# A change to a kernel

A Trainium2 kernel in raw Bass. Each change is traced through the code before it is run; then its result is given, and at the end why.

## The inputs

From the reference program:

~~~python
D_MODEL = 1024
BATCH = 1
SEQ = 512
DEPTH = 1
DEC_BATCH = 1
DEC_SEQ = 32
PAST_LEN = 1024
CHUNK = 64
N_META = 16
CONV_CH = 512
CONV_WIDTH = 31
SB_HEADS = 8
SB_HEAD_DIM = 64
SB_WIDTH = SB_HEADS * SB_HEAD_DIM
MIX_WIDTH = CONV_CH + SB_WIDTH
IN_WIDTH = 2 * CONV_CH + 3 * SB_WIDTH
Q_BLOCK = 128
N_GROUPS = 4
EXPERTS_PER_GROUP = 8
N_EXPERTS = N_GROUPS * EXPERTS_PER_GROUP
TOP_K = 2
D_EXPERT = 256
EPS = 1e-6
kernel_name = 'hymba_conformer_stickbreak_hmoe_stream'
_drawn_inputs = setup_inputs
def setup_inputs(seed: int = 0) -> dict:
    key = jax.random.key(seed)
    ks = jax.random.split(key, 24)
    f32 = jnp.float32
    nrm = lambda k, shape, s: jax.random.normal(k, shape, f32) * s
    return {
        'x_prompt': nrm(ks[0], (BATCH, SEQ, D_MODEL), 1.0),
        'x_sample': nrm(ks[1], (DEC_BATCH, DEC_SEQ, D_MODEL), 1.0),
        'cache_k': nrm(ks[2], (DEPTH, DEC_BATCH, PAST_LEN, SB_HEADS, SB_HEAD_DIM), 1.0),
        'cache_v': nrm(ks[3], (DEPTH, DEC_BATCH, PAST_LEN, SB_HEADS, SB_HEAD_DIM), 1.0),
        'cache_conv': nrm(ks[4], (DEPTH, DEC_BATCH, CONV_WIDTH - 1, CONV_CH), 0.5),
        'meta_tokens': nrm(ks[5], (N_META, D_MODEL), 1.0),
        'g_mix': 1.0 + nrm(ks[6], (DEPTH, D_MODEL), 0.02),
        'w_in': nrm(ks[7], (DEPTH, D_MODEL, IN_WIDTH), D_MODEL ** -0.5),
        'conv_w': nrm(ks[8], (DEPTH, CONV_WIDTH, CONV_CH), CONV_WIDTH ** -0.5),
        'conv_b': nrm(ks[9], (DEPTH, CONV_CH), 0.02),
        'conv_ln_g': 1.0 + nrm(ks[10], (DEPTH, CONV_CH), 0.02),
        'conv_ln_b': nrm(ks[11], (DEPTH, CONV_CH), 0.02),
        'g_sb': 1.0 + nrm(ks[12], (DEPTH, SB_WIDTH), 0.02),
        'w_out': nrm(ks[13], (DEPTH, MIX_WIDTH, D_MODEL), MIX_WIDTH ** -0.5),
        'g_ffn': 1.0 + nrm(ks[14], (DEPTH, D_MODEL), 0.02),
        'w_router_group': nrm(ks[15], (DEPTH, D_MODEL, N_GROUPS), D_MODEL ** -0.5),
        'b_router_group': nrm(ks[16], (DEPTH, N_GROUPS), 0.01),
        'w_router_expert': nrm(ks[17], (DEPTH, D_MODEL, N_EXPERTS), D_MODEL ** -0.5),
        'b_router_expert': nrm(ks[18], (DEPTH, N_EXPERTS), 0.01),
        'w_expert_in': nrm(ks[19], (DEPTH, N_EXPERTS, D_MODEL, 2 * D_EXPERT), D_MODEL ** -0.5),
        'w_expert_out': nrm(ks[20], (DEPTH, N_EXPERTS, D_EXPERT, D_MODEL), D_EXPERT ** -0.5),
        'g_final': 1.0 + nrm(ks[21], (D_MODEL,), 0.02),
    }
def setup_inputs(seed=0):
    import zlib
    import numpy as np
    out = dict(_drawn_inputs(seed))
    spreads = {}
    factors = {'conv_ln_b': 3.663,
     'g_ffn': 2.726,
     'b_router_group': 8.0,
     'b_router_expert': 4.091,
     'g_final': 2.749}
    for name, (base, spread) in spreads.items():
        noise = np.random.default_rng([zlib.crc32(name.encode()), seed]).standard_normal(out[name].shape)
        drawn = base * np.exp(spread * noise) if base else spread * noise
        out[name] = __import__('jax').numpy.asarray(drawn.astype(out[name].dtype))
    for name, factor in factors.items():
        out[name] = (out[name] * factor).astype(out[name].dtype)
    return out
~~~

## The kernel

This version passes the check below. Parts that the changes do not touch are left out, as marked.

~~~python
from contextlib import ExitStack
import concourse.bass as bass
from concourse import mybir
ALU = mybir.AluOpType
ACT = mybir.ActivationFunctionType
AX = mybir.AxisListType
F32 = mybir.dt.float32
F32R = mybir.dt.float32r
BF16 = mybir.dt.bfloat16
I32 = mybir.dt.int32
U32 = mybir.dt.uint32
P = 128
# ... lines 13 to 15 left out
NI = CC // P
# ... lines 17 to 28 left out
EPS = 1e-6
NEG = -1.0e30
NG, EPG, NE, FE = 4, 8, 32, 256
TILE = 64
NTILE = COLS // TILE
BIGF = 65536.0
# ... lines 35 to 41 stand in the diff
LAG = 5
WSLOTS = 6
WARM = 12
HSLOTS = 3
MORE_TURNED, MORE_XT, MORE_GU, MORE_SIL, MORE_ACT, MORE_ACT_TURNED, MORE_ACT_T, MORE_ROWS, MORE_SCALED = range(1, 10)
MORE = MORE_SCALED
def build(nc, x_prompt, x_sample, cache_k, cache_v, cache_conv, meta, g_mix, w_in, conv_w, conv_b,
          ln_g, ln_b, g_sb, w_out, g_ffn, w_rg, b_rg, w_re, b_re, w_ei, w_eo, g_fin,
          y_p, y_s, nk_p, nv_p, ncv_p, nk_s, nv_s, ncv_s):
    with ExitStack() as ctx:
        def sb(name, shape, dt=F32):
            return ctx.enter_context(nc.sbuf_tensor(name, shape, dt))
        def sem(name):
            return ctx.enter_context(nc.semaphore(name))
        ps = ctx.enter_context(nc.psum_tensor("ps", [P, 8, 512], F32))
# ... lines 57 to 65 left out
        big = sb("big", [P, 4 * 6144])
# ... lines 67 to 73 left out
        ident = sb("ident", [P, P])
# ... lines 75 to 77 left out
        identb = sb("identb", [P, P], BF16)
# ... lines 79 to 85 left out
        eps = sb("eps", [P, 1])
# ... lines 87 to 92 left out
        ckt = cw[:, 0:4096].rearrange("p (i s) -> p i s", i=NI)
        cv = cw[:, 4096:8192].rearrange("p (b c) -> p b c", b=8)
        wout = cw[:, :].rearrange("p (k n) -> p k n", k=8)
        def part(lo, n):
            return big[:, lo:lo + n]
        win = [part(s * 1024, 1024).rearrange("p (k n) -> p k n", k=KD) for s in range(WSLOTS)]
        wv = part(6144, 4096).rearrange("p (k n) -> p k n", k=KD)
        ckraw = part(10240, 4096).rearrange("p (b c) -> p b c", b=8)
        conv = part(14336, 4 * (UW - HIST)).rearrange("p (i t) -> p i t", i=NI)
        yc = part(16704, NI * COLS).rearrange("p (i t) -> p i t", i=NI)
# ... lines 103 to 106 left out
        h1 = [part(21568 + 1024 * b, 1024) for b in range(2)]
        qpair = part(21568, 2 * NI * 64).rearrange("p (a i t) -> p a i t", a=2, i=NI)
        sgm = [part(23616, COLS), part(6144, COLS)]
        vecrow = part(24192, P)
        lnsq = lowf[:, 0:NI * COLS].rearrange("p (i t) -> p i t", i=NI)
        lnv = part(12288, COLS)
        lnt = part(12864, COLS)
        lnr = part(13440, COLS)
        convrow = part(10240, CC)
        histrow = part(10752, CC)
        sq1 = part(14336, D)
        def two(lo):
            return part(lo, 1024).rearrange("p (a t) -> p a t", a=2)
        za = [two(1024 * b) for b in range(2)]
        el = [two(2048 + 1024 * b) for b in range(3)]
        wt = [two(5120 + 1024 * b) for b in range(3)]
        cs = [two(8192 + 1024 * b) for b in range(2)]
        cs_few = [part(10240 + 256 * b, 256) for b in range(2)]
        osq = [part(19008 + 512 * b, 512) for b in range(2)]
        orn = [part(20032 + 512 * b, 512) for b in range(2)]
        orn2 = part(21056, 512)
        ot = part(21568, 256)
        otsq = part(21824, 256)
        headsum = part(24192, P)
        ko = [part(14336 + 512 * b, 512) for b in range(4)] + [part(22080, 512)]
        co = [part(22592, 512), part(23104, 512)]
# ... lines 133 to 136 left out
        slots = [part(6144 * q, 6144) for q in range(4)] + [lowf[:, 6144 * q:6144 * q + 6144] for q in range(2)]
# ... lines 138 to 186 left out
        y0 = [part(1024 * c, 1024) for c in range(NC)]
        y1 = [part(5120 + 1024 * c, 1024) for c in range(NC)]
        yo = [part(10240 + 1024 * c, 1024) for c in range(NC)]
        gfn = part(15360, 1024)
        sq3 = part(16384, 1024)
# ... lines 192 to 200 left out
        ck_loaded = sem("ck_loaded")
        cv_loaded = sem("cv_loaded")
        wout_loaded = sem("wout_loaded")
# ... lines 204 to 226 left out
        qk_done = sem("qk_done")
# ... lines 228 to 236 left out
        ckt_ready = [sem(f"ckt_ready{r}") for r in range(2)]
# ... lines 238 to 243 left out
        cs_ready = sem("cs_ready")
        zr_ready = sem("zr_ready")
        w_ready = sem("w_ready")
        av_done = sem("av_done")
        o_ready = sem("o_ready")
# ... lines 249 to 254 stand in the diff
        mixb_ready = sem("mixb_ready")
        ko_turned = sem("ko_turned")
        ko_ready = sem("ko_ready")
        ko_stored = sem("ko_stored")
        co_turned = sem("co_turned")
# ... lines 260 to 317 left out
        few, many = [], []
        for unit, (q0, p0, blocks) in enumerate([(S0, 32, 9), (512, 0, 5)]):
            for n in range(blocks):
                own = n == 0
                b = blocks - 1 - n
                st = dict(unit=unit, n=HEADS * 32, first=own, last=n == blocks - 1,
                          rows=(p0, p0 + 32) if own else (0, P), q0=q0, p0=p0, b=b, own=own)
                few.append(st)
        for i in range(NI):
            for b in range(3, -1, -1):
                many.append(dict(pair=i, b=b, n=512 - P * b, first=b == 3, last=b == 0, rows=(0, P)))
        for lst, bufs in ((few, cs_few), (many, cs)):
            for j, st in enumerate(lst):
                st.update(cs=bufs[j % 2], old=bufs[(j - 1) % 2], before=lst[j - 1] if j else None)
        steps, a, b = [], list(few), list(many)
# ... lines 333 to 337 left out
        for s, st in enumerate(steps):
            st["s"] = s
        sums = [sum(not st["last"] for st in steps[:s + 1]) for s in range(NS)]
        order = list(steps)
        order.insert(MEAN_AT, dict(ln="mean"))
        NQ = len(order)
        for q, st in enumerate(order):
# ... lines 345 to 352 stand in the diff
            if "pair" in st:
                return ps[:, st["bank"]:st["bank"] + 2, 0:st["n"]]
            return ps[st["rows"][0]:st["rows"][1], st["bank"], 0:st["n"]]
        def of_step(t, st):
            if "pair" in st:
                return t[:, :, 0:st["n"]]
            return t[st["rows"][0]:st["rows"][1], 0, 0:st["n"]]
# ... lines 360 to 374 left out
        def each_further_tile(eng, tile, before=lambda: None):
# ... lines 376 to 389 left out
        def _(sp):
# ... lines 391 to 417 left out
            for j, lo in enumerate(starts):
# ... lines 419 to 421 left out
                if j == WSLOTS:
                    sp.wait_ge(small_ready, 3)
                    sp.dma_start(ckraw, cache_k[0, 0].rearrange("(b p) h d -> p b (h d)", p=P)).then_inc(ck_loaded, 16)
# ... lines 425 to 432 left out
            sp.wait_ge(av_done, few[8]["s"] + 1)
            sp.dma_start(wout, w_out[0].rearrange("(k p) n -> p k n", p=P)).then_inc(wout_loaded, 16)
# ... lines 435 to 471 left out
            sp.wait_ge(mixb_ready, NC)
# ... lines 473 to 540 left out
        def _(pool):
# ... lines 542 to 584 left out
            for i in range(NI):
                pool.wait_ge(qk_done, 2 * i + 2)
# ... lines 587 to 590 left out
            pool.memset(headsum, 0.0).then_inc(pool_chain, 1)
            pool.wait_ge(pool_chain, 1)
            for r in (0, 64):
                pool.memset(headsum[r:r + 64, r:r + 64], -0.5 / HD).then_inc(pool_chain, 1)
            pool.wait_ge(pool_chain, 3)
            pool.memset(eps[:, :], EPS).then_inc(pool_chain, 1)
            for q in range(NQ):
                i = q - MEAN_AT + NI
                if 1 <= i < NI:
# ... lines 600 to 602 left out
                    pool.tensor_tensor(lnt, yc[:, 0, :] if i == 1 else lnt, yc[:, i, :], ALU.add).then_inc(ln_summed, 1)
                i = q - MEAN_AT - 1
                if 1 <= i < NI:
# ... lines 606 to 608 left out
                    pool.tensor_tensor(lnr, lnsq[:, 0, :] if i == 1 else lnr, lnsq[:, i, :], ALU.add).then_inc(ln_summed, 1)
# ... lines 610 to 620 left out
                new, old, own = st["cs"], st["old"], of_step(el[s % 3], st)
                if "pair" in st:
                    c0 = P * st["b"]
                    pool.wait_ge(el_ready, s + 1)
                    if st["first"]:
                        pool.tensor_copy(new[:, :, c0:c0 + P], own[:, :, 0:P]).then_inc(cs_ready, 1)
                    else:
                        pool.wait_ge(cs_ready, sums[st["before"]["s"]])
                        pool.tensor_copy(new[:, :, c0:c0 + P], own[:, :, 0:P])
                        pool.tensor_tensor(new[:, :, c0 + P:512], old[:, :, c0 + P:512], own[:, :, P:n],
                                           ALU.add).then_inc(cs_ready, 1)
                elif st["first"]:
                    pool.memset(new[:, 0:n], 0.0).then_inc(pool_chain, 1)
                    pool.wait_ge(el_ready, s + 1)
                    pool.wait_ge(pool_chain, 4 + st["unit"] + 1)
                    pool.tensor_copy(new[r0:r1, 0:n], own).then_inc(cs_ready, 1)
                else:
                    pool.wait_ge(el_ready, s + 1)
                    pool.wait_ge(cs_ready, sums[st["before"]["s"]])
                    pool.tensor_tensor(new[:, 0:n], old[:, 0:n], own, ALU.add).then_inc(cs_ready, 1)
# ... lines 641 to 752 left out
        def _(pe):
            pe.wait_ge(const_ready, N_CONST)
            pe.wait_ge(vec_loaded, 16 * 5)
            pe.transpose(ps[:, 7, 0:24], vecrow[0:24, :], ident[0:24, 0:24]).then_inc(small_turned, 1)
            def turn_input(c):
# ... lines 758 to 762 left out
                for k in range(KD):
                    mm = pe.transpose(pt[:, k, 0:w], h1[c % 2][0:w, P * k:P * k + P], ident[0:w, 0:w])
                mm.then_inc(h_turned, 1)
            def values(c):
# ... lines 767 to 770 left out
                for k in range(KD):
                    if c == 0 and k % 2 == 0:
                        pe.wait_ge(wv_loaded[k // 2], 16)
                    if w == P:
                        mm = pe.matmul(ps[0:w, 4 + c % 2, :], ht[:, k, P * c:P * c + w], wv[:, k, :],
                                       start=k == 0, stop=k == KD - 1)
                        continue
                    for n in range(2):
                        mm = pe.matmul(ps[w * n:w * n + w, 4 + n, 0:CC // 2], ht[:, k, P * c:P * c + w],
                                       wv[:, k, CC // 2 * n:CC // 2 * n + CC // 2], start=k == 0, stop=k == KD - 1,
                                       skip_group_check=True)
# ... lines 782 to 789 left out
            for i in range(NI):
                mm = pe.transpose(ps[:, 7, 31 * i:31 * i + 31], convrow[0:TAPS, P * i:P * i + P], ident[0:TAPS, 0:TAPS])
            mm.then_inc(small_turned, 1)
            pe.wait_ge(hist_loaded, 16)
            for i in range(NI):
                mm = pe.transpose(ps[:, 6, 30 * i:30 * i + 30], histrow[0:HIST, P * i:P * i + P], ident[0:HIST, 0:HIST])
# ... lines 796 to 798 left out
            def product(j, half, k, w, h, first, last):
                cols = slice(HALF * half, HALF * half + HALF)
                return pe.matmul(ps[:, proj_bank(j) + half, 0:HALF], w[:, k, :], h[:, k, cols], start=first, stop=last,
                                 skip_group_check=True)
# ... lines 803 to 816 left out
            for j in range(1, 16):
# ... lines 818 to 821 left out
                elif j == 3:
                    pe.wait_ge(small_ready, 3)
                elif 4 <= j < 12 and j % 2 == 0:
                    pe.wait_ge(sig_done, (j - 4) // 2 + 1)
                elif 4 <= j < 12:
                    pe.wait_ge(u_done, (j - 5) // 2 + 1)
                elif j >= 12:
                    pe.wait_ge(qk_done, j - 11)
                for half in range(2):
                    for k in range(KD):
# ... lines 832 to 855 stand in the diff
                gone = order[q - 3]
                if "s" in gone:
                    pe.wait_ge(w_ready, gone["s"] + 1)
                else:
                    pe.wait_ge(dev_ready, NI)
            def scores(st):
                bank_free(st["q"])
                bank = st["bank"]
                if "pair" in st:
                    i, b = st["pair"], st["b"]
                    for a in range(2):
                        pe.matmul(ps[:, bank + a, 0:st["n"]], kt[64 * a:64 * a + 64, i, P * b:P * b + P],
                                  qt[64 * a:64 * a + 64, i, P * b:512], start=True, stop=True)
                    for a in range(2):
                        mm = pe.matmul(ps[:, bank + a, 0:P], identb[:, :], negb[:, :], start=False, stop=True,
                                       skip_group_check=True)
# ... lines 872 to 889 stand in the diff
            def reduce_later(st):
                s, (r0, r1), n = st["s"], st["rows"], st["n"]
                pe.wait_ge(el_ready, s + 1)
                if not st["first"]:
                    pe.wait_ge(cs_ready, sums[st["before"]["s"]])
                if "pair" in st:
                    bank, c0 = st["bank"], P * st["b"]
                    if not st["first"]:
                        for a in range(2):
                            pe.matmul(ps[:, bank + a, P:n], nones[:, :], st["old"][:, a, c0 + P:512], start=False, stop=True,
                                      skip_group_check=True)
                    for a in range(2):
                        mm = pe.matmul(ps[:, bank + a, 0:n], ntri[:, :], el[s % 3][:, a, 0:n], start=False, stop=True,
                                       skip_group_check=True)
                else:
                    if not st["first"]:
                        pe.matmul(ps[:, st["bank"], 0:n], nones[:, :], st["old"][:, 0:n], start=False, stop=True,
                                  skip_group_check=True)
                    mm = pe.matmul(scored(st), ntri[r0:r1, r0:r1], of_step(el[s % 3], st), start=False, stop=True,
                                   skip_group_check=True)
                mm.then_inc(zr_ready, 1)
            def weigh(st):
                s, w, b = st["s"], wt[st["s"] % 3], st["b"]
                r0, r1 = st["rows"]
# ... lines 914 to 919 stand in the diff
                        mm = pe.matmul(ps[64 * a:64 * a + 64, 0, P * b:512], v[:, b, lo:lo + 64], w[:, a, 0:st["n"]],
                                       start=st["first"], stop=True, skip_group_check=True)
                else:
                    pe.wait_ge(w_ready, s + 1)
                    for h in (0, 2, 4, 6, 1, 3, 5, 7):
                        if st["own"]:
                            vals = v[r0:r1, 4, 64 * h:64 * h + 64]
                        elif st["unit"] == 0:
                            if h == 0 and b == 7:
                                pe.wait_ge(cv_loaded, 16)
# ... lines 930 to 942 stand in the diff
                mm.then_inc(mean_done, 1)
            def variance():
                pe.wait_ge(w_ready, order[NQ - 3]["s"] + 1)
                pe.wait_ge(ln_summed, 2 * (NI - 1))
                for half in range(2):
                    mm = pe.matmul(ps[:, 6 + half, 0:HALF], nones[:, :], lnr[:, HALF * half:HALF * half + HALF],
# ... lines 949 to 962 stand in the diff
                elif c >= 2:
                    pe.wait_ge(ko_ready, c - 1)
                w = ROWS[c]
                for i in range(NI):
                    mm = pe.transpose(ps[0:w, 2 + c % 2, P * i:P * i + P], kt[:, i, P * c:P * c + w], ident[:, :])
                mm.then_inc(ko_turned, 1)
            def turn_co():
                pe.wait_ge(ko_ready, 4)
                for b, lo in enumerate((US - HIST, US + TS)):
                    for i in range(NI):
                        mm = pe.transpose(ps[0:HIST, 3 * b, P * i:P * i + P], u[:, i, lo:lo + HIST], ident[:, :])
                    mm.then_inc(co_turned, 1)
            LATE = (4, 5, 6, 7, 0, 1, 2, 3)
            def project(c, ks, ns=(0, 1)):
                w = ROWS[c]
                def ready(k):
                    if c == 0 or c == 1:
                        pe.wait_ge(mixa_ready if k < NI else mixb_ready, k + 1 if k < NI else k - 2)
                if w < P:
                    for k in ks:
                        for n in ns:
                            mm = pe.matmul(ps[w * n:w * n + w, 4 + n, :], mixt[:, k, P * c:P * c + w],
                                           wout[:, k, 512 * n:512 * n + 512], start=k == LATE[0], stop=k == LATE[-1],
                                           skip_group_check=True)
                    mm.then_inc(res_done, 1)
                    return
                for n in ns:
                    for k in ks:
                        if n == ns[0]:
                            ready(k)
                        mm = pe.matmul(ps[0:w, 4 + 2 * (c % 2) + n, :], mixt[:, k, P * c:P * c + w],
                                       wout[:, k, 512 * n:512 * n + 512], start=k == LATE[0], stop=k == LATE[-1],
                                       skip_group_check=True)
                if ks[-1] == LATE[-1] and ns[-1] == 1:
                    mm.then_inc(res_done, 1)
# ... lines 998 to 1011 stand in the diff
                    else:
# ... lines 1013 to 1032 stand in the diff
            project(1, (7,))
            turn_ko(4)
            turn_co()
            def turn_h2(c):
                w = ROWS[c]
# ... lines 1038 to 1043 left out
                for k in range(KD):
                    mm = pe.transpose(pt[:, k, 0:w], h2[c % 2][0:w, P * k:P * k + P], ident[0:w, 0:w])
                mm.then_inc(h2_turned, 1)
            def logits(c):
                if c == 0:
                    pe.wait_ge(router_loaded, 16 * 5)
                    pe.wait_ge(mixb_ready, NC)
# ... lines 1051 to 1054 left out
                for k in range(KD):
                    mm = pe.matmul(ps[0:w, 2 + c % 2, 0:36], h2t[:, k, P * c:P * c + w], wrt[:, k, :],
                                   start=k == 0, stop=k == KD - 1, skip_group_check=True)
                mm.then_inc(logit_done, 1)
            def positions(c):
                w = ROWS[c]
                pe.wait_ge(picks_ready, c + 1)
                for a in range(c + 1):
                    r = ROWS[a]
                    mm = pe.matmul(ps[0:w, 2 + c % 2, 64:64 + NE], (tril if a == c else onesb)[0:r, 0:w],
                                   mb[0:r, NE * a:NE * a + NE], start=a == 0, stop=a == c, skip_group_check=True)
                mm.then_inc(pos_done, 1)
            def totals():
                pe.wait_ge(x2_ready, NC + 1)
                for c in range(NC):
                    w = ROWS[c]
                    mm = pe.matmul(ps[:, 5, 0:NE], onesb[0:w, :], mb[0:w, NE * c:NE * c + NE],
                                   start=c == 0, stop=c == NC - 1, skip_group_check=True)
                mm.then_inc(pos_done, 1)
            def table(c):
# ... lines 1075 to 1079 left out
                for half in range(2):
                    for k in range(2):
                        mm = pe.matmul(ps[TILE * half:TILE * half + TILE, 6, 0:2 * PAIRS], place[c][0:w, k, :],
                                       entry[c][0:w, k].rearrange("p f (g h) -> p h f g", h=2)[:, half],
                                       start=k == 0 and c == 0, stop=k == 1 and c == NC - 1, skip_group_check=True)
                if c == NC - 1:
                    mm.then_inc(tab_summed, 1)
            def gate_table():
                pe.wait_ge(gentry_ready, NC)
                for c in range(NC):
                    w = ROWS[c]
                    for half in range(2):
                        for k in range(2):
                            mm = pe.matmul(ps[TILE * half:TILE * half + TILE, 7, 0:PAIRS], place[c][0:w, k, :],
                                           gentry[c][0:w, k].rearrange("p (g h) -> p h g", h=2)[:, half],
                                           start=k == 0 and c == 0, stop=k == 1 and c == NC - 1, skip_group_check=True)
                mm.then_inc(gates_summed, 1)
            def busy(n):
                for _ in range(n):
                    pe.matmul(ps[:, 7, 0:P], ident[:, :], ident[:, :], start=True, stop=True)
            project(0, LATE[4:])
            project(1, LATE[4:])
            turn_h2(0)
            pe.wait_ge(x2_ready, 1)
            project(2, LATE, (0,))
            logits(0)
            turn_h2(1)
            project(2, LATE, (1,))
            logits(1)
            pe.wait_ge(x2_ready, 2)
            project(3, LATE, (0,))
# ... lines 1111 to 1165 left out
            def down(g, s, n):
# ... lines 1167 to 1173 left out
                for m in range(2):
                    for k in range(2):
                        for half in range(2):
                            mm = pe.matmul(ps[TILE * half:TILE * half + TILE, 4 + m, :],
                                           gact_t[:, k, TILE * half:TILE * half + TILE],
                                           wo[2 * s + half][:, k, 512 * m:512 * m + 512], start=k == 0, stop=k == 1,
                                           skip_group_check=True)
# ... lines 1181 to 1189 left out
            def more(n, e, t):
                pe.wait_ge(more_gathered, n * 16 + 16)
                pe.sem_inc(pe_passed, 1)
                for k in range(KD):
                    mm = pe.transpose(ps[:, k // 4, P * (k % 4):P * (k % 4) + TILE], xg[0][0:TILE, P * k:P * k + P],
                                      ident[0:TILE, 0:TILE])
# ... lines 1196 to 1204 left out
                for k in range(2):
                    mm = pe.transpose(ps[:, 6, P * k:P * k + TILE], gact[0:TILE, P * k:P * k + P],
                                      ident[0:TILE, 0:TILE])
# ... lines 1208 to 1217 left out
        def _(act):
# ... lines 1219 to 1226 left out
            def copy_v(c):
                w = ROWS[c]
                act.wait_ge(v_done, c + 1)
                if w == P:
                    act.copy(v[0:w, c, :], ps[0:w, 4 + c % 2, :]).then_inc(v_ready, 1)
                    return
                for n in range(2):
                    act.copy(v[0:w, c, CC // 2 * n:CC // 2 * n + CC // 2], ps[w * n:w * n + w, 4 + n, 0:CC // 2]).then_inc(v_ready, 1)
            act.wait_ge(small_turned, 1)
            act.copy(vt[:, :], ps[:, 7, 0:24]).then_inc(small_ready, 1)
# ... lines 1237 to 1241 left out
            act.copy(cwt[:, :, :], ps[:, 7, 0:NI * TAPS].rearrange("p (i j) -> p i j", i=NI)).then_inc(small_ready, 1)
            act.wait_ge(small_turned, 3)
            act.copy(u[:, :, US:US + HIST], ps[:, 6, 0:NI * HIST].rearrange("p (i j) -> p i j", i=NI)).then_inc(small_ready, 1)
            def upper(j):
# ... lines 1246 to 1248 left out
                act.copy(w_hi[j % HSLOTS], win[j % WSLOTS]).then_inc(w_hi_ready, 1)
# ... lines 1250 to 1263 left out
            for i in range(NI):
                act.wait_ge(proj_done, 9 + 2 * i)
                act.activation(kt[:, i, :].rearrange("p (a t) -> p a t", a=2), banks(8 + 2 * i), ACT.Copy).then_inc(qk_done, 1)
                if 8 + 2 * i + HSLOTS < 16:
                    upper(8 + 2 * i + HSLOTS)
                act.wait_ge(proj_done, 10 + 2 * i)
                act.activation(qt[:, i, :].rearrange("p (a t) -> p a t", a=2), banks(9 + 2 * i), ACT.Copy,
# ... lines 1271 to 1280 stand in the diff
                if s >= 3:
                    act.wait_ge(av_done, s - 2)
                act.activation(of_step(wt[s % 3], st), scored(st), ACT.Exp).then_inc(w_ready, 1)
            def softplus_parts(st):
                s = st["s"]
# ... lines 1286 to 1291 left out
                act.activation(a, a, ACT.Exp, scale=-1.0).then_inc(l_chain, 1)
                act.wait_ge(l_chain, 3 * s + 2)
                act.activation(a, a, ACT.Ln, bias=1.0).then_inc(l_chain, 1)
            def head_roots(i):
                r = orn[i % 2]
# ... lines 1297 to 1303 stand in the diff
                act.square(orn2, r).then_inc(orn_ready, 1)
            def ln_roots():
                act.wait_ge(lnv_ready, 1)
                act.activation(lnr, lnv, ACT.Ln).then_inc(lnr_done, 1)
                act.wait_ge(lnr_done, 1)
                act.activation(lnr, lnr, ACT.Exp, scale=-0.5).then_inc(lnr_done, 1)
                act.wait_ge(lnr_done, 2)
                act.square(lnt, lnr).then_inc(lnr_done, 1)
            for q in range(NQ + 2):
                if step_at(q - 2):
# ... lines 1314 to 1328 stand in the diff
                act.activation(mixt[:, i, :], yc[:, i, :], ACT.Silu, bias=vt[:, 16 + i:17 + i],
                               scale=vt[:, 12 + i:13 + i]).then_inc(mixa_ready, 1)
            def copy_h2t(c):
                w = ROWS[c]
                act.wait_ge(h2_turned, c + 1)
                act.copy(h2t[:, :, P * c:P * c + w],
# ... lines 1335 to 1367 left out
            def gated_rows(g, s, n):
# ... lines 1369 to 1372 left out
                act.activation(yg[s].rearrange("p (m n) -> p m n", m=2), ps[:, 4:6, :],
                               ACT.Copy, scale=gat[s]).then_inc(yg_ready, 1)
# ... lines 1375 to 1378 left out
            def more(n, e, t):
# ... lines 1380 to 1383 left out
                act.activation(yg[0][0:TILE].rearrange("p (m n) -> p m n", m=2), ps[0:TILE, 4:6, :], ACT.Copy,
                               scale=more_tab[:, 2:3]).then_inc(more_chain, 1)
# ... lines 1386 to 1393 left out
        def _(dve):
# ... lines 1395 to 1398 left out
            def link(ins):
                chain[0] += 1
                ins.then_inc(dve_chain, 1)
                dve.wait_ge(dve_chain, chain[0])
            def rstd(dst, src, scale):
                dve.tensor_scalar(dst, src, scale, EPS, ALU.mult, ALU.add).then_inc(var_ready, 1)
# ... lines 1405 to 1448 left out
            def tap(units):
# ... lines 1450 to 1456 left out
                else:
                    dve.wait_ge(dve_chain, tapped[i])
                    ins = dve.scalar_tensor_tensor(conv[:, i, :], u[:, i, j:j + CW], cwt[:, i, j:j + 1],
                                                   conv[:, i, :], ALU.mult, ALU.add)
# ... lines 1461 to 1464 left out
                if j == TAPS - 1:
                    dve.wait_ge(dve_chain, tapped[i])
                    for dst, src in ((yc[:, i, 0:TP], conv[:, i, 0:TP]), (yc[:, i, S0:COLS], conv[:, i, US:US + TS])):
                        dve.tensor_scalar(dst, src, vt[:, 8 + i:9 + i], None, ALU.add).then_inc(yc_ready, 1)
            dve.wait_ge(small_ready, 3)
            lower(3)
            early = list(TAPS_EARLY)
# ... lines 1472 to 1490 left out
            def deviation(i):
# ... lines 1492 to 1494 left out
                bank = order[MEAN_AT]["bank"]
                dve.scalar_tensor_tensor(halves(yc[:, i, :]), ps[:, bank:bank + 2, 0:HALF], 1.0 / CC,
                                         halves(yc[:, i, :]), ALU.mult, ALU.add).then_inc(dev_ready, 1)
            def variances():
                dve.wait_ge(var_done, 1)
                dve.tensor_scalar(halves(lnv), ps[:, 6:8, 0:HALF], -1.0 / CC, EPS, ALU.mult, ALU.add).then_inc(lnv_ready, 1)
            def refine():
# ... lines 1502 to 1504 left out
                link(dve.scalar_tensor_tensor(lnr, lnt, 1.5, lnr, ALU.add, ALU.mult))
# ... lines 1506 to 1508 left out
            def softplus(st):
                s = st["s"]
                dve.wait_ge(l_chain, 3 * s + 3)
                if s >= 3:
                    dve.wait_ge(zr_ready, s - 2)
                    dve.wait_ge(cs_ready, sums[s - 3])
                dve.scalar_tensor_tensor(of_step(el[s % 3], st), scored(st), 0.0, of_step(za[s % 2], st),
                                         ALU.max, ALU.add).then_inc(el_ready, 1)
            def pair_out(i):
                dve.wait_ge(av_done, many[4 * i + 3]["s"] + 1)
                dve.tensor_copy(mixt[:, NI + i, 0:512], ps[:, 0, 0:512]).then_inc(o_ready, 1)
            def head_squares(i):
                m = mixt[:, NI + i, 0:512]
                dve.wait_ge(o_ready, i + 1)
                if i >= 2:
                    dve.wait_ge(osq_summed, i - 1)
# ... lines 1525 to 1531 stand in the diff
            def few_normed():
                rooted[0] += 1
                dve.wait_ge(rstd_ready, rooted[0])
                o4 = ot.rearrange("p (f d) -> p f d", d=HD)
                dve.tensor_tensor(o4, o4, stat_o.unsqueeze(2).broadcast_to([P, 4, HD]), ALU.mult).then_inc(onorm_ready, 1)
            def few_in():
                dve.wait_ge(o_turned, 1)
# ... lines 1539 to 1551 stand in the diff
                w = ROWS[c]
                dve.wait_ge(ko_turned, c + 1)
                dve.tensor_copy(ko[c][0:w, :], ps[0:w, 2 + c % 2, :]).then_inc(ko_ready, 1)
# ... lines 1555 to 1593 stand in the diff
            copy_co(0)
            copy_co(1)
            def wide(t, n):
                return t.unsqueeze(2).broadcast_to([P, NC, n])
            def c3(t):
                return t.rearrange("p (c n) -> p c n", c=NC)
            def residual(c):
                w = ROWS[c]
                dve.wait_ge(res_done, c + 1)
                if w == P:
                    dve.tensor_tensor(x[0:w, c, :].rearrange("p (a n) -> p a n", a=2), x[0:w, c, :].rearrange("p (a n) -> p a n", a=2),
                                      ps[0:w, 4 + 2 * (c % 2):6 + 2 * (c % 2), :], ALU.add).then_inc(x2_ready, 1)
                else:
                    for n in range(2):
                        cols = slice(512 * n, 512 * n + 512)
                        dve.tensor_tensor(x[0:w, c, cols], x[0:w, c, cols], ps[w * n:w * n + w, 4 + n, :], ALU.add).then_inc(x2_ready, 1)
            def normed_h2(c):
# ... lines 1611 to 1621 left out
                if w == P:
                    dve.tensor_scalar(stat[0:w, 32 + c:33 + c], stat[0:w, 8 + c:9 + c], 1.0 / D, EPS, ALU.mult, ALU.add).then_inc(var_ready, 1)
                else:
                    link(dve.tensor_scalar(stat[0:w, 8 + c:9 + c], stat[0:w, 8 + c:9 + c], 1.0 / D, EPS, ALU.mult, ALU.add))
                    dve.wait_ge(ssq2_ready, c + 2)
                    dve.scalar_tensor_tensor(stat[0:w, 32 + c:33 + c], stat[0:w, 45:46], 1.0 / D, stat[0:w, 8 + c:9 + c],
                                             ALU.mult, ALU.add).then_inc(var_ready, 1)
# ... lines 1629 to 1632 left out
            def choose(c):
# ... lines 1634 to 1636 left out
                link(dve.tensor_tensor(lg[0:w, c, :], ps[0:w, 2 + c % 2, 0:36], bias36[0:w, :], ALU.add))
# ... lines 1638 to 1642 left out
                link(dve.scalar_tensor_tensor(le3, gother[0:w].unsqueeze(2).broadcast_to([w, NG, EPG]), -NEG, le3,
                                              ALU.mult, ALU.add))
                link(dve.max(top8[0:w, c, :], lge))
                link(dve.max_index(at8[0:w, :], top8[0:w, c, :], lge))
                link(dve.tensor_scalar(picked[0:w, :], at8[0:w, 0:2], beyond[0:w, c:c + 1], None, ALU.add))
                link(dve.tensor_tensor(pick[c][0:w], io32[0:w].unsqueeze(1).broadcast_to([w, 2, NE]),
                                       picked[0:w].unsqueeze(2).broadcast_to([w, 2, NE]), ALU.is_equal))
                dve.tensor_tensor(mb[0:w, NE * c:NE * c + NE], pick[c][0:w, 0, :], pick[c][0:w, 1, :], ALU.add).then_inc(picks_ready, 1)
            def place_at(c):
# ... lines 1652 to 1654 left out
                if c < 2:
                    for k in range(2):
                        link(dve.tensor_tensor(few32[0:w], pos, pick[c][0:w, k, :], ALU.mult))
                        ins = dve.tensor_reduce(at[0:w, c, k:k + 1], few32[0:w], AX.X, ALU.add)
                        if k == 0:
                            link(ins)
                else:
                    t = tmp[0:w, 0:2 * NE].rearrange("p (k e) -> p k e", k=2)
                    link(dve.tensor_tensor(t, pos.unsqueeze(1).broadcast_to([w, 2, NE]), pick[c][0:w], ALU.mult))
                    ins = dve.tensor_reduce(at[0:w, c, :], t, AX.X, ALU.add)
# ... lines 1665 to 1717 left out
            dve.tensor_scalar(tab[:, :, 0:2], sums2, BIGF, None, ALU.add).then_inc(tab_ready, 1)
# ... lines 1719 to 1787 left out
            def add_experts(c):
# ... lines 1789 to 1791 left out
                dve.tensor_tensor(x[0:w, c, :], x[0:w, c, :], y0[c][0:w, :], ALU.add).then_inc(sum_ready, 1)
            def mean_square(c):
                w = ROWS[c]
                dve.wait_ge(ssq3_ready, c + 1)
                dve.tensor_scalar(stat[0:w, 40 + c:41 + c], stat[0:w, 16 + c:17 + c], 1.0 / D, EPS, ALU.mult, ALU.add).then_inc(var_ready, 1)
# ... lines 1797 to 1833 left out
~~~

## The check

Each version is built for the chip and then run in the instruction-level simulator with its race detector on. The run must end, and the outputs must be finite and agree with the reference within bounds. A version can fail by a data race, a semaphore race, a deadlock, NaN or inf, wrong values, a read of memory that it has not written, or a refusal by the build. The simulator fills memory that was never written with NaN and refuses most reads of bytes that still belong to an earlier tile. The race detector takes semaphore waits and drains, with what follows from them, as order. Queue order serves between TensorE's matmuls and transposes, except in the row-tile case below; on another engine it does not order a compute instruction's write after an earlier compute instruction's read, whatever the distance. It also counts as data races, when nothing orders them, two engines on one PSUM bank and 32-partition quadrant, reads included; two matmuls from different row tiles of one tiling mode into one bank and quadrant; and two Pool instructions in which different Q7 cores both read or both write the same 16 partitions, the cores being counted from each operand's start partition. A wait on an engine's compute instruction covers its earlier compute instructions. Most reads of SBUF or PSUM bytes last written under another tensor's name are refused, padding included.

## Change 1, to the kernel above

~~~diff
--- before.py
+++ after.py
@@ -35,7 +35,7 @@
 PAIRS = NE // 2
 RING = 3
 HALVED = 2
-TAPS_EARLY = (10, 13, 13, 9, 9, 9, 9, 9, 10)
+TAPS_EARLY = (10, 13, 13, 9, 9, 9, 9, 9, 13)
 POOL_LOW = 3
 TAPS_STEP = 2
 MEAN_AT = 26
@@ -249,6 +249,7 @@
         osq_ready = sem("osq_ready")
         osq_summed = sem("osq_summed")
         orn_ready = sem("orn_ready")
+        few_copied = sem("few_copied")
         onorm_ready = sem("onorm_ready")
         o_turned = sem("o_turned")
         mixa_ready = sem("mixa_ready")
@@ -345,8 +346,13 @@
             st["q"], st["bank"] = q, (2, 4, 6)[(NQ - 1 - q) % 3]
         few_end = few[-1]["q"]
         pair_end = [many[4 * i + 3]["q"] for i in range(NI)]
-        NORM_AT = (few_end + 9, few_end + 10, max(few_end + 11, pair_end[2] + 6))
-        assert few_end + 10 >= pair_end[1] + 5 and NORM_AT[2] < NQ + 1
+        NORM_AT = (few_end + 6, few_end + 9, few_end + 12)
+        assert all(NORM_AT[i] >= pair_end[i] + 4 for i in range(3)) and NORM_AT[2] == NQ
+        SUM_BANK = (1, 1, 1, 0)
+        CK_AT = {0: 2, 1: 3, 3: 4, 4: 5, 6: 6, 7: 7}
+        CK_BANK = (0, 1, 3, 7, 3, 7, 3, 7)
+        for q, n in CK_AT.items():
+            assert all(p["q"] > q + 1 for p in few if p["unit"] == 0 and not p["own"] and p["b"] == 7 - n)
         def step_at(q):
             return order[q] if 0 <= q < NQ and "s" in order[q] else None
         def scored(st):
@@ -832,24 +838,18 @@
                         for m, (w, h) in enumerate(((w_hi[j % HSLOTS], ht_hi), (w_hi[j % HSLOTS], ht_lo), (w_lo[j % WSLOTS], ht_hi))):
                             mm = product(j, half, k, w, h, k == 0 and m == 0, k == KD - 1 and m == 2)
                 mm.then_inc(proj_done, 1)
-            pe.wait_ge(ck_loaded, 16)
-            for n in range(8):
+            def turn_ck(n):
                 b = 7 - n
                 if n >= 4:
-                    pe.wait_ge(ckt_ready[n % 2], (n - 4) // 2 + 1)
-                elif n % 2 == 0:
-                    pe.wait_ge(qk_done, 5 + n // 2)
+                    pe.wait_ge(ckt_ready[n % 2], n // 2)
                 for i in range(NI):
-                    mm = pe.transpose(ps[:, n % 4, P * i:P * i + P], ckraw[:, b, P * i:P * i + P], ident[:, :])
+                    mm = pe.transpose(ps[:, CK_BANK[n], P * i:P * i + P], ckraw[:, b, P * i:P * i + P], ident[:, :])
                 mm.then_inc(ck_turned, 1)
-                if n == 0:
-                    continue
-                if n == 1:
-                    pe.wait_ge(qk_done, 7)
-                pe.matmul(ps[:, 4, 0:P], ident[:, :], ident[:, :], start=True, stop=True, skip_group_check=True)
+            pe.wait_ge(ck_loaded, 16)
+            pe.wait_ge(qk_done, 5)
+            turn_ck(0)
+            turn_ck(1)
             pe.wait_ge(qk_done, 8)
-            pe.wait_ge(ckt_ready[0], 4)
-            pe.wait_ge(ckt_ready[1], 4)
             def bank_free(q):
                 if q < 3:
                     return
@@ -872,18 +872,21 @@
                     mm.then_inc(z_ready, 1)
                     return
                 z = ps[:, bank, :]
-                q0, n, (r0, r1) = st["q0"], st["n"], st["rows"]
+                q0, (r0, r1) = st["q0"], st["rows"]
                 for i in range(NI):
                     if st["own"]:
                         keys = kt[:, i, q0:q0 + 32]
                     elif st["unit"] == 0:
+                        if i == 0:
+                            n = 7 - st["b"]
+                            pe.wait_ge(ckt_ready[n % 2], n // 2 + 1)
                         keys = ckt[:, i, P * st["b"]:P * st["b"] + P]
                     else:
                         keys = kt[:, i, P * st["b"]:P * st["b"] + P]
                     mm = pe.matmul(z[r0:r1, 64 * i:64 * i + 64], keys, qpair[:, 1 - st["unit"], i, :],
                                    start=i == 0, stop=True, skip_group_check=True)
                 if st["own"]:
-                    mm = pe.matmul(z[r0:r1, 0:n], identb[r0:r1, r0:r1],
+                    mm = pe.matmul(z[r0:r1, 0:st["n"]], identb[r0:r1, r0:r1],
                                    negb[r0:r1, r0:r1].unsqueeze(1).broadcast_to([r1 - r0, HEADS, 32]),
                                    start=False, stop=True, skip_group_check=True)
                 mm.then_inc(z_ready, 1)
@@ -914,6 +917,8 @@
                 if "pair" in st:
                     if st["first"] and st["pair"]:
                         pe.wait_ge(o_ready, st["pair"])
+                    elif st["first"]:
+                        pe.wait_ge(ckt_ready[0], 1)
                     pe.wait_ge(w_ready, s + 1)
                     for a in range(2):
                         lo = P * st["pair"] + 64 * a
@@ -930,13 +935,15 @@
                             vals = cv[:, b, 64 * h:64 * h + 64]
                         else:
                             vals = v[:, b, 64 * h:64 * h + 64]
+                        if st["s"] == 0 and h == 0:
+                            pe.wait_ge(ckt_ready[1], 1)
                         p, n = 32 * (h // 2), P * st["unit"] + 64 * (h % 2)
                         mm = pe.matmul(ps[p:p + 32, 1, n:n + 64], w[r0:r1, 0, 32 * h:32 * h + 32], vals,
                                        start=st["first"] and st["unit"] == 0 and h % 2 == 0, stop=True, skip_group_check=True)
                 mm.then_inc(av_done, 1)
             def mean():
-                bank_free(MEAN_AT)
                 pe.wait_ge(ln_summed, NI - 1)
+                pe.wait_ge(mixb_ready, 1)
                 for half in range(2):
                     mm = pe.matmul(ps[:, order[MEAN_AT]["bank"] + half, 0:HALF], nones[:, :], lnt[:, HALF * half:HALF * half + HALF],
                                    start=True, stop=True)
@@ -949,14 +956,18 @@
                                    start=True, stop=True)
                 mm.then_inc(var_done, 1)
             def turn_few():
+                bank_free(MEAN_AT)
                 pe.wait_ge(onorm_ready, 1)
                 for unit in range(2):
-                    mm = pe.transpose(ps[:, 1, P * unit:P * unit + P], ot[:, P * unit:P * unit + P], ident[:, :])
+                    mm = pe.transpose(ps[:, order[MEAN_AT]["bank"] + unit, 320:320 + P], ot[:, P * unit:P * unit + P], ident[:, :])
                 mm.then_inc(o_turned, 1)
             def head_sums(i):
                 pe.wait_ge(osq_ready, i + 1)
-                pe.wait_ge(mixb_ready, i + 1)
-                pe.matmul(ps[:, 1, 0:512], headsum, osq[i % 2], start=True, stop=True).then_inc(osq_summed, 1)
+                if i == 0:
+                    pe.wait_ge(few_copied, 1)
+                elif i < 3:
+                    pe.wait_ge(mixb_ready, i + 1)
+                pe.matmul(ps[:, SUM_BANK[i], 0:512], headsum, osq[i % 2], start=True, stop=True).then_inc(osq_summed, 1)
             def turn_ko(c):
                 if c == 0:
                     pe.wait_ge(w_ready, NS)
@@ -998,14 +1009,10 @@
             pe.wait_ge(v_ready, NC + 1)
             pe.wait_ge(qpair_ready, 1 + 2 * NI)
             for q in range(NQ + 3):
-                if q == NQ + 1:
-                    pe.wait_ge(w_ready, order[NQ - 2]["s"] + 1)
-                    pe.wait_ge(wout_loaded, 16)
-                    project(0, (4, 5), (0,))
-                if q == NQ + 2:
-                    project(0, (4, 5), (1,))
                 if q >= 3 and step_at(q - 2):
                     reduce_later(step_at(q - 2))
+                if q == MEAN_AT:
+                    turn_few()
                 if q < NQ:
                     if step_at(q):
                         scores(step_at(q))
@@ -1013,20 +1020,24 @@
                         mean()
                 if q == 2:
                     reduce_later(step_at(0))
+                if q in CK_AT:
+                    turn_ck(CK_AT[q])
                 if step_at(q - 3):
                     weigh(step_at(q - 3))
-                if q == few_end + 6:
-                    turn_few()
                 if q in NORM_AT:
                     head_sums(NORM_AT.index(q))
                 if q == NQ + 1:
                     variance()
-            project(0, (6,))
-            head_sums(3)
+                    pe.wait_ge(w_ready, order[NQ - 2]["s"] + 1)
+                    pe.wait_ge(wout_loaded, 16)
+                    project(0, LATE[0:2])
             turn_ko(0)
             turn_ko(1)
             pe.wait_ge(lnv_ready, 1)
-            project(1, LATE[0:3])
+            project(1, LATE[0:2])
+            head_sums(3)
+            project(0, (6,))
+            project(1, (6,))
             turn_ko(2)
             turn_ko(3)
             project(0, (7,))
@@ -1271,10 +1282,11 @@
                                scale=HD ** -0.5).then_inc(qk_done, 1)
                 if 9 + 2 * i + HSLOTS < 16:
                     upper(9 + 2 * i + HSLOTS)
-            for n in range(0, 8, 2):
+            def copy_ck(n):
                 b = 7 - n
                 act.wait_ge(ck_turned, n + 1)
-                act.copy(ckt[:, :, P * b:P * b + P], ps[:, n % 4, :].rearrange("p (i t) -> p i t", i=NI)).then_inc(ckt_ready[0], 1)
+                act.copy(ckt[:, :, P * b:P * b + P], ps[:, CK_BANK[n], :].rearrange("p (i t) -> p i t", i=NI)).then_inc(ckt_ready[0], 1)
+            copy_ck(0)
             def weights(st):
                 s = st["s"]
                 act.wait_ge(zr_ready, s + 1)
@@ -1297,7 +1309,7 @@
                 act.wait_ge(osq_summed, i + 1)
                 if i >= 1:
                     act.wait_ge(mixb_ready, i + 1)
-                act.activation(r, ps[:, 1, 0:512], ACT.Ln, scale=-2.0, bias=eps[:, :]).then_inc(orn_ready, 1)
+                act.activation(r, ps[:, SUM_BANK[i], 0:512], ACT.Ln, scale=-2.0, bias=eps[:, :]).then_inc(orn_ready, 1)
                 act.wait_ge(orn_ready, 3 * i + 1)
                 act.activation(r, r, ACT.Exp, scale=-0.5).then_inc(orn_ready, 1)
                 act.wait_ge(orn_ready, 3 * i + 2)
@@ -1314,15 +1326,16 @@
                     weights(step_at(q - 2))
                 if step_at(q):
                     softplus_parts(step_at(q))
-                if q in (MEAN_AT + 1, MEAN_AT + 2):
-                    for i in range(2):
-                        i += 2 * (q - MEAN_AT - 1)
+                if CK_AT.get(q, 1) % 2 == 0:
+                    copy_ck(CK_AT[q])
+                if q == MEAN_AT + 2:
+                    for i in range(NI):
                         act.wait_ge(dev_ready, i + 1)
                         act.square(lnsq[:, i, :], yc[:, i, :]).then_inc(devsq_ready, 1)
-                if q - 1 in NORM_AT:
+                if q - 1 in NORM_AT[0:2]:
                     head_roots(NORM_AT.index(q - 1))
-            assert NORM_AT[2] + 1 < NQ + 2 <= pair_end[3] + 4
             ln_roots()
+            head_roots(2)
             head_roots(3)
             for i in range(NI):
                 act.wait_ge(norm_ready, i + 1)
@@ -1525,7 +1538,8 @@
                 dve.tensor_tensor(osq[i % 2], m, m, ALU.mult).then_inc(osq_ready, 1)
             def few_out():
                 dve.wait_ge(av_done, few[-1]["s"] + 1)
-                link(dve.tensor_copy(ot, ps[:, 1, 0:256]))
+                dve.tensor_copy(ot, ps[:, 1, 0:256]).then_inc(few_copied, 1)
+                dve.wait_ge(few_copied, 1)
                 link(dve.tensor_tensor(otsq, ot, ot, ALU.mult))
                 link(dve.tensor_reduce(stat_o, otsq.rearrange("p (f d) -> p f d", d=HD), AX.X, ALU.add))
                 dve.tensor_scalar(stat_o, stat_o, 1.0 / HD, EPS, ALU.mult, ALU.add).then_inc(var_ready, 1)
@@ -1539,13 +1553,13 @@
                 for unit in range(2):
                     lo = 512 + 32 * (1 - unit)
                     ins = dve.tensor_tensor(mixt[:, NI:2 * NI, lo:lo + 32],
-                                            ps[:, 1, P * unit:P * unit + P].rearrange("p (i t) -> p i t", i=NI),
+                                            ps[:, order[MEAN_AT]["bank"] + unit, 320:320 + P].rearrange("p (i t) -> p i t", i=NI),
                                             vt[:, 20:24].unsqueeze(2).broadcast_to([P, NI, 32]), ALU.mult)
                 ins.then_inc(mixb_ready, 1)
             def heads_normed(i):
                 r, m = orn[i % 2], mixt[:, NI + i, 0:512]
                 dve.wait_ge(orn_ready, 3 * i + 3)
-                link(dve.scalar_tensor_tensor(orn2, ps[:, 1, 0:512], -0.5 * EPS, orn2, ALU.add, ALU.mult))
+                link(dve.scalar_tensor_tensor(orn2, ps[:, SUM_BANK[i], 0:512], -0.5 * EPS, orn2, ALU.add, ALU.mult))
                 link(dve.scalar_tensor_tensor(r, orn2, 1.5, r, ALU.add, ALU.mult))
                 dve.scalar_tensor_tensor(m, m, vt[:, 20 + i:21 + i], r, ALU.mult, ALU.mult).then_inc(mixb_ready, 1)
             def copy_ko(c):
@@ -1555,39 +1569,43 @@
             def copy_co(b):
                 dve.wait_ge(co_turned, b + 1)
                 dve.tensor_copy(co[b][0:HIST, :], ps[0:HIST, 3 * b, :]).then_inc(co_ready, 1)
-            for n in range(1, 8, 2):
+            def copy_ck(n):
                 b = 7 - n
                 dve.wait_ge(ck_turned, n + 1)
-                dve.tensor_copy(ckt[:, :, P * b:P * b + P], ps[:, n % 4, :].rearrange("p (i t) -> p i t", i=NI)).then_inc(ckt_ready[1], 1)
-            for q in range(NQ + 3):
+                dve.tensor_copy(ckt[:, :, P * b:P * b + P], ps[:, CK_BANK[n], :].rearrange("p (i t) -> p i t", i=NI)).then_inc(ckt_ready[1], 1)
+            copy_ck(1)
+            for q in range(NQ + 2):
                 if q - 3 in pair_end:
                     pair_out(pair_end.index(q - 3))
-                st = step_at(q)
+                if q == MEAN_AT:
+                    few_in()
+                if step_at(q):
+                    softplus(step_at(q))
+                if CK_AT.get(q, 0) % 2:
+                    copy_ck(CK_AT[q])
                 if q == few_end + 4:
                     few_out()
-                if q == few_end + 5:
+                if q == few_end + 6:
                     few_normed()
-                if q - 2 in NORM_AT:
-                    heads_normed(NORM_AT.index(q - 2))
-                if st:
-                    softplus(st)
                 if q - 3 in pair_end:
                     head_squares(pair_end.index(q - 3))
                 if q in (MEAN_AT, MEAN_AT + 1):
                     for i in range(2):
                         deviation(2 * (q - MEAN_AT) + i)
+                if q - 2 in NORM_AT:
+                    heads_normed(NORM_AT.index(q - 2))
                 for _ in range(1 if q < few_end and q % 3 < 2 else 2):
                     tap(NI)
-                if q == few_end + 6:
-                    few_in()
-                if q == NQ + 1:
-                    variances()
             assert not any(taps_left)
+            variances()
+            pair_out(3)
+            head_squares(3)
             refine()
             for i in range(NI):
                 normed(i)
             copy_ko(0)
             copy_ko(1)
+            heads_normed(2)
             heads_normed(3)
             for c in range(2, NC):
                 copy_ko(c)
~~~

### Trace

1. The hunks, in the diff's order.
   - `TAPS_EARLY` ends in 13 instead of 10, so more convolution taps run early on DVE.
   - New semaphore `few_copied`.
   - New `NORM_AT`, `SUM_BANK`, `CK_AT` and `CK_BANK`, with asserts.
   - PE: the eight cache-key transposes become `turn_ck(n)`. n = 0 and 1 run before the step loop, n = 2..7 inside it, in banks 0, 1, 3, 7. Filler matmuls and the `ckt_ready` waits of 4 go.
   - `scores` waits per block on `ckt_ready`. `weigh` waits on `ckt_ready` before banks 0 and 1.
   - `mean` waits on `mixb_ready` instead of `bank_free`. `turn_few` moves to the mean's bank pair, columns 320 to 447. `head_sums` uses `SUM_BANK` and `few_copied`.
   - The PE tail order of `project`, `head_sums(3)` and `turn_ko` changes.
   - ACT and DVE: `copy_ck` moves into the loops, the squares all run at `MEAN_AT + 2`, and `head_roots(2)`, `few_out`, `few_in`, `pair_out(3)` and `variances` move.

2. Step numbering. `few` has 9 + 5 = 14 entries and `many` has 16, so NQ = 31 with the mean. The assert `NORM_AT[2] == NQ` asks for `few_end` = 19. Two few steps then one pair step, repeated, gives few j at q = 3*(j//2) + j%2, so few[13] is at q = 19. The pair steps are then at 2, 5, 8, 11, 14, 17, 20 to 25 and 27 to 30. `pair_end` = 11, 21, 25, 30 and `NORM_AT` = 25, 28, 31, which are at least 15, 25 and 29. The asserts hold on this order. The interleaving lines are left out, but it matches `q < few_end and q % 3 < 2`.

3. Do the new transposes collide with score banks? The bank is (2, 4, 6)[(30 - q) % 3], so q % 3 = 0, 1, 2 give banks 2, 6, 4. Few steps use bank 2 or 6 alone and early pair steps use 4 and 5. Banks 3 and 7 are first needed by pairs at q = 21 and 22. By then `scores` has waited `ckt_ready` 4 on both semaphores, at q = 10 (n = 6) and q = 12 (n = 7). No collision.

4. Reuse of banks 3 and 7: n = 4 waits `ckt_ready[0]` >= 2, which is copies n = 0 and 2. n = 5 waits `ckt_ready[1]` >= 2, copies 1 and 3. n = 6 and 7 wait for 3. Each names the copy that frees its bank. Banks 0 and 1: the first pair weigh waits `ckt_ready[0]` >= 1 and step 0's weigh waits `ckt_ready[1]` >= 1. These close.

5. The transposes' source now stays live longer: `ckraw` is read until q = 7. Who writes those bytes meanwhile? `ckraw = part(10240, 4096)` viewed `(b c)` with c = 512, so `ckraw[:, 0, :]` is columns 10240 to 10751 of `big`. `cs_few = [part(10240 + 256 * b, 256) for b in range(2)]` is 10240 to 10495 and 10496 to 10751. The two `cs_few` buffers cover exactly block b = 0, and `turn_ck(7)` reads b = 7 - 7 = 0.

6. When is `cs_few` first written? Pool at q = 0, s = 0: `pool.memset(new[:, 0:n], 0.0)` with `new` = `cs_few[0]`, n = 256, all 128 partitions, followed by the copy that increments `cs_ready`. The printed memset comes before `pool.wait_ge(el_ready, s + 1)`.

7. Can PE reach `turn_ck(7)` before that write? Trip q = 0: scores(0), `turn_ck(2)`. q = 1: scores(1), `turn_ck(3)`. q = 2: scores(2), `reduce_later(step 0)`, which is first and needs no `cs_ready`. q = 3: `reduce_later(step_at(1))` is few[1], not first, so it executes `pe.wait_ge(cs_ready, sums[0])`. `sums[0]` is 1, as step 0 is not last. This precedes `turn_ck(4)` in the same trip. So PE passes q = 3 only after Pool has overwritten part of `ckraw` block 0, while the read of block 0 is at q = 7.

8. In the passing version all eight transposes stood before the step loop. Pool's memset of `cs_few[0]` still had to be ordered after the transpose of b = 0. Pool's printed `qk_done` wait of 8 does not give that: in the old code n = 7 also waited for `ckt_ready[1]`, so it could run after the eighth `qk_done`. `pool_chain` is Pool's own, and `el_ready` comes after the memset. The race detector accepted the old version, so an order from PE's transposes (or their copies) to Pool must lie in the omitted Pool lines. The diff changes no Pool line.

9. What does such a wait do now? On `ck_turned` 8, or on `ckt_ready` 4, Pool stops before the first `cs_ready` increment. PE has issued n = 0..3, so `ck_turned` stands at 4 and each `ckt_ready` at 2. PE stands at q = 3 for `cs_ready` 1. Pool waits for transposes that PE issues only at q = 3 to 7. ACT and DVE then stop for lack of PE results. This is a cycle.

10. If the omitted order is weaker, for example `z_ready`, whose wait covers earlier PE work, there is no hang. Then the s = 6 write of `cs_few` by Pool stands unordered against `turn_ck(7)`: a data race, with destroyed keys besides. Neither case can pass, since step 7 holds on every schedule.

11. Remaining places, briefly. `turn_few` writes bank 4 + unit at 320 to 447, in the mean's pair, after `bank_free(26)`. The mean then writes 0:HALF after `mixb_ready` 1, which `few_in` gives after reading. With COLS = 576, HALF is 288, so columns are disjoint. `few_copied` orders `head_sums(0)` in bank 1 after `few_out`. `head_sums(3)` uses bank 0 after `osq_ready` 4, which follows `pair_out(3)`. No fault appears there.

12. Forecast: the source of the last key transpose shares bytes with the running sums that PE must have before reaching it. The natural guard on those bytes, a wait for all eight transposes or copies, makes Pool and PE wait on each other. A data race is the second candidate, should the omitted guard be a weaker wait.

Verdict before the run: it deadlocks (chance of passing: 4 in 100).

### Result

The version failed with a data race.

~~~text
RaceCondition: Single-core race (core 0)
READ(big) without proper synchronization with prior op WRITE(big) which is Pool instruction #48, but this READ is only synchronized with Pool instructions through #47.
Prior Instruction I-501 :  PL TensorTensor wait:S[cs_ready]>=4 out=[dt.float32@big_set+10496:[[24576, 128], [1, 256]]] in=[dt.float32@big_set+10240:[[24576, 128], [1, 256]], dt.float32@big_set+3072:[[24576, 128], [1, 256]]] op=AluOpType.add  update:S[cs_ready]++1
Current Instruction I-2166 :  PE Matmult out=[dt.float32@ps_set+3840:[[4096, 128], [1, 128]]] in=[dt.float32@ident_set:[[128, 128], [1, 128]], dt.float32@big_set+10496:[[24576, 128], [1, 128]]] start_tensor_calc=True stop_tensor_calc=True is_transpose=True tile_size=(128, 128) tile_position=(0, 0) 
~~~

## Trying a fix

Steps 5 to 7 and 10 found it. Matmult I-2166 is `turn_ck(7)`, i = 2, reading `ckraw` block 0 at 10496; Pool I-501 is the s = 4 write of `cs_few[1]`. Block 0 must be turned before the loop; swapping buffers instead would rest on unseen allocations.

~~~diff
--- before.py
+++ after.py
@@ -352,6 +352,7 @@
         CK_AT = {0: 2, 1: 3, 3: 4, 4: 5, 6: 6, 7: 7}
         CK_BANK = (0, 1, 3, 7, 3, 7, 3, 7)
+        CK_BLOCK = (7, 0, 6, 5, 4, 3, 2, 1)
         for q, n in CK_AT.items():
-            assert all(p["q"] > q + 1 for p in few if p["unit"] == 0 and not p["own"] and p["b"] == 7 - n)
+            assert all(p["q"] > q + 1 for p in few if p["unit"] == 0 and not p["own"] and p["b"] == CK_BLOCK[n])
         def step_at(q):
             return order[q] if 0 <= q < NQ and "s" in order[q] else None
@@ -840,5 +841,5 @@
                 mm.then_inc(proj_done, 1)
             def turn_ck(n):
-                b = 7 - n
+                b = CK_BLOCK[n]
                 if n >= 4:
                     pe.wait_ge(ckt_ready[n % 2], n // 2)
@@ -879,5 +880,5 @@
                     elif st["unit"] == 0:
                         if i == 0:
-                            n = 7 - st["b"]
+                            n = CK_BLOCK.index(st["b"])
                             pe.wait_ge(ckt_ready[n % 2], n // 2 + 1)
                         keys = ckt[:, i, P * st["b"]:P * st["b"] + P]
@@ -1284,5 +1285,5 @@
                     upper(9 + 2 * i + HSLOTS)
             def copy_ck(n):
-                b = 7 - n
+                b = CK_BLOCK[n]
                 act.wait_ge(ck_turned, n + 1)
                 act.copy(ckt[:, :, P * b:P * b + P], ps[:, CK_BANK[n], :].rearrange("p (i t) -> p i t", i=NI)).then_inc(ckt_ready[0], 1)
@@ -1571,5 +1572,5 @@
                 dve.tensor_copy(co[b][0:HIST, :], ps[0:HIST, 3 * b, :]).then_inc(co_ready, 1)
             def copy_ck(n):
-                b = 7 - n
+                b = CK_BLOCK[n]
                 dve.wait_ge(ck_turned, n + 1)
                 dve.tensor_copy(ckt[:, :, P * b:P * b + P], ps[:, CK_BANK[n], :].rearrange("p (i t) -> p i t", i=NI)).then_inc(ckt_ready[1], 1)
~~~

Block 0 becomes n = 1, turned before the first scores, so no running sum can precede its read. Blocks 6 to 1 are first needed at q = 3, 4, 6, 7, 9 and 10, each past its turn at q = 0, 1, 3, 4, 6 and 7. Semaphore counts and banks stay. The chief risk is that the unseen guard before Pool's first memset, likely a step-linked wait, does not cover n = 1, or that a later fault was hidden. Chance of passing: 87 in 100.

The patched version passed the check.

The run confirms that turning block 0 as n = 1, before the loop, cures the fault; the patched version was not run on a chip. The change keeps its two early and six in-loop transposes; only the block order differs. "Block 0 must be turned before the loop" is too strong: it could also be turned in trips 0 to 2 if Pool's memset waited for it, or `cs_few` could move to columns that are free by then, which cannot be confirmed with some allocations left out.

## Why change 1 failed

The deciding rule is the check's: waits must order a read against another engine's write. Before the change all eight transposes preceded `scores`, and for the adds `el_ready` ordered Pool after them; the memset's guard is not printed. A chip would be harmed too: the code overwrites keys before reading them (not run).

The trace in hindsight. Steps 5 to 7 found the overlap and the overwriting correctly. Step 8 holds, but for the memset alone: "an order from PE's transposes (or their copies) to Pool must lie in the omitted Pool lines". For the sums, printed lines already gave it: DVE waited `ck_turned` 8 in its old loop before its `softplus` raised `el_ready`, and Pool's adds follow `pool.wait_ge(el_ready, s + 1)`. Only the memset stands before that wait; a wait for all eight transposes was one guess at its guard, and the failing run met no such cycle.

Step 9 built a deadlock on that guess, and step 12 went wrong in ranking it above the printed fault, although step 10 held the race. Step 10 named the s = 6 write. The race begins earlier: PE's last waits on `cs_ready` before the read are for 4 at q = 6 and 3 at q = 7, so step 4's increment, the fifth, is already uncovered, on the step order that step 2 inferred.

To carry over. When a change moves reads of a staging buffer later, list every buffer carved from the same columns and check that each write that reuses them is ordered after the read at its new place. A reusing write that the reader has waited for is ordered, but it has already destroyed the data. Rank the conflict that printed lines prove above a cycle that needs an assumed wait.
